# A change to a kernel

A Trainium2 kernel in raw Bass. Each change is traced through the code before it is run; then its result is given, and at the end why.

## The inputs

From the reference program:

~~~python
D_MODEL = 1024
BATCH = 1
SEQ = 512
DEPTH = 2
HEAD_DIM = 64
N_HEADS = 16
D_MIX = N_HEADS * HEAD_DIM
N_HEADS_A = 8
N_KV_A = 2
WINDOW = 128
N_HEADS_B = 4
MOBA_BLOCK = 256
MOBA_TOPK = 3
N_HEADS_C = 4
C_KV_LATENT = 128
N_IDX_HEADS = 4
IDX_DIM = 64
DSA_TOPK = 256
D_FF = 2816
N_BUCKETS = 32
MAX_DISTANCE = 128
RMS_EPS = 1e-6
Q_BLOCK = 128
A_Q = N_HEADS_A * HEAD_DIM
A_KV = N_KV_A * HEAD_DIM
B_QKV = N_HEADS_B * HEAD_DIM
C_Q = N_HEADS_C * HEAD_DIM
C_QIDX = N_IDX_HEADS * IDX_DIM
COL_SIZES = (A_Q, A_KV, A_KV, B_QKV, B_QKV, B_QKV, C_Q, C_KV_LATENT, C_QIDX, IDX_DIM, N_IDX_HEADS)
D_IN = A_Q + 2 * A_KV + 3 * B_QKV + C_Q + C_KV_LATENT + C_QIDX + IDX_DIM + N_IDX_HEADS
N_A_LAYERS = DEPTH // 2
N_B_LAYERS = DEPTH - N_A_LAYERS
A_HEADS = 8
A_HEAD_DIM = D_MODEL // A_HEADS // 2
B_HEADS = 16
B_HEAD_DIM = D_MODEL // B_HEADS
CONV_WIDTH = 3
SUBLN_EPS = 1e-5
NEG_INF = -1e30
_drawn_inputs = setup_inputs
def setup_inputs(seed=0):
    out = dict(first_inputs(seed))
    for name, value in second_inputs(seed + 1).items():
        if name != "x":
            out[name + "_2"] = value
    return out
def setup_inputs(seed=0):
    import zlib
    import numpy as np
    out = dict(_drawn_inputs(seed))
    spreads = {}
    factors = {'a_lam_q1_2': 3.794, 'a_lam_k1_2': 3.22, 'b_f_2': 25.896, 'b_norm_pre_2': 6.304}
    for name, (base, spread) in spreads.items():
        noise = np.random.default_rng([zlib.crc32(name.encode()), seed]).standard_normal(out[name].shape)
        drawn = base * np.exp(spread * noise) if base else spread * noise
        out[name] = __import__('jax').numpy.asarray(drawn.astype(out[name].dtype))
    for name, factor in factors.items():
        out[name] = (out[name] * factor).astype(out[name].dtype)
    return out
~~~

## The kernel

This version passes the check below. Parts that the changes do not touch are left out, as marked.

~~~python
import math
from contextlib import ExitStack
import numpy as np
import concourse.bass as bass
from concourse import mybir
T, D, F, P = 512, 1024, 2816, 128
DEPTH, HD = 2, 64
KT, NT = D // P, T // P
FB = F // P
HALVES = 2
FH = FB // HALVES
BUCKETS, MAX_DIST, WINDOW = 32, 128, 128
D_IN, D_KVF = 2244, 2064
HA, HB, HC, HI = 8, 4, 4, 4
TOPK = T // 4
SCALE = HD ** -0.5
# ... lines 17 to 20 left out
NEAR = 2 * P
SPAN = T + P
PACK = P * NT * (NT + 1) // 2
LAMBDA_INIT = 0.8 - 0.6 * math.exp(0.0)
QP, KA, KB, CKV, QI, KI, VA, VB = 0, 8, 9, 11, 12, 14, 15, 16
W_IN_COLS = {KA: 4, KB: 8, KB + 1: 9, CKV: 14, QI: 15, QI + 1: 16, KI: 17, VA: 5, VB: 10, VB + 1: 11} | {
# ... lines 27 to 32 stand in the diff
         "b_norm_pre_2", "b_norm_post_2", "ffn_norm_pre_2", "ffn_norm_post_2"]
GAIN_ROWS = {"ffn1_norm": 2, "mix_norm": 2, "ffn2_norm": 2, "ffn_norm_pre_2": 2, "ffn_norm_post_2": 2}
ALL_STAGES = ["ffn1_0", "mix_0", "ffn2_0", "ffn1_1", "mix_1", "ffn2_1", "final", "diff", "conv_0", "fox", "conv_1"]
def kind(name):
    return "ffn" if name[:3] == "ffn" else name.split("_")[0]
def off(i):
    return P * i * (i + 1) // 2
WIDE = dict(phases=[[(3, 0)], [(2, 0), (0, 3 * P)], [(1, 0)]], tiles=[slice(3, 4), slice(0, 3, 2), slice(1, 2)],
# ... lines 41 to 43 left out
NARROW = dict(phases=[[(3, 0), (2, NEAR)], [(1, 0), (0, NEAR)], []], tiles=[slice(2, 4), slice(0, 2), None],
# ... lines 45 to 78 left out
def program(nc, A, out, stages):
    f32, f32r = mybir.dt.float32, mybir.dt.float32r
    ALU, ACT, AX = mybir.AluOpType, mybir.ActivationFunctionType, mybir.AxisListType
    DS = bass.ds
    UNIT, BASE = [], {}
# ... lines 84 to 96 left out
    XT_USES = KT // 2
    pre_norms = [n for n in stages if n != "final"]
    PRE = {}
# ... lines 100 to 165 left out
    with ctx:
# ... lines 167 to 172 left out
        def put(name, shape, at=None, dt=f32):
            size = 4 * int(np.prod(shape[1:]))
            return nc.alloc_sbuf_tensor_at(name, shape, dt, offset=room(size) if at is None else at)
        def sem(name):
            return ctx.enter_context(nc.semaphore(name))
# ... lines 178 to 202 left out
        xtok, ytok = put("xtok", [P, NT, D], val_at), put("ytok", [P, NT, D], big_at)
# ... lines 204 to 249 left out
        gain_rows, gains = put("gain_rows", [P, P], turned_at), put("gains", [P, P])
# ... lines 251 to 265 left out
        tok_sum = put("tok_sum", [P, NT])
        tok_sq = put("tok_sq", [P, NT, D], big_at)
# ... lines 268 to 274 left out
        brow_d = [nc.dram_tensor(f"bias_rows{i}", [8, P, SPAN], f32, kind="Internal") for i in range(3)]
        brow_one = [nc.dram_tensor(f"bias_row{i}", [8, SPAN], f32, kind="Internal") for i in range(3)]
        bank = [ctx.enter_context(nc.psum_tensor(f"bank{i}", [P, T], f32)) for i in range(8)]
        FIRST = {BASE[n] + i: bank[3 + 2 * (i // 2) + (BASE[n] + i) % 2]
                 for n in stages if n != "final" for i in range(4 if kind(n) == "conv" else 2)}
        def result(c):
            return FIRST.get(c, bank[c % 2])
        STATB, OUT = bank[2], bank[7]
        HALF = [slice(0, T // 2), slice(T // 2, T)]
        STAT_HALF = [STATB[:, HALF[0]], OUT[:, HALF[1]]]
        EARLY_HALF = [bank[3], bank[4]]
        DOTS = [bank[3], bank[4], bank[5], bank[6]]
        TURN = [bank[5], bank[6]]
        Q_RING = 3
        PAIR_S = [bank[3], bank[4]]
        raw_full = [sem("raw_full0"), sem("raw_full1")]
# ... lines 291 to 297 stand in the diff
        tab_mm, tab_row, tab_dram, tab_back = sem("tab_mm"), sem("tab_row"), sem("tab_dram"), sem("tab_back")
        tab_one = sem("tab_one")
        ssq_ready, pool_step = sem("ssq_ready"), sem("pool_step")
        sq_ready, h_used = sem("sq_ready"), sem("h_used")
        tok_step, tok_spread = sem("tok_step"), sem("tok_spread")
        sum_ready, rms_ready, rstd_ready = sem("sum_ready"), sem("rms_ready"), sem("rstd_ready")
        t_ready, hhi_ready, h_ready = sem("t_ready"), sem("hhi_ready"), sem("h_ready")
# ... lines 305 to 330 left out
        def wait_evacuated(eng, c, j=0):
            eng.wait_ge(bank_free[c % 2], XT_USES + c // 2 + 1 + j)
# ... lines 333 to 373 left out
        gain_at, at = {}, 0
        for g in GAINS:
            for l in range(GAIN_ROWS.get(g, 1)):
                gain_at[g, l] = at
                at += KT
        def gain(name, l, k):
            return gains[:, gain_at[name, l] + k:gain_at[name, l] + k + 1]
# ... lines 381 to 389 left out
        out_units = {n: BASE[n] + len(UNITS[kind(n)]) - KT for n in stages}
        BEFORE = {b: a for a, b in NEXT.items()} | {stages[0]: None}
# ... lines 392 to 394 left out
        CONV_FF = {n: sum(FB for m in stages[:i] if kind(m) == "conv") for i, n in enumerate(stages)}
        def wait_x(eng, stage, k):
            if stage is None:
                eng.wait_ge(bank_free[k % 2], k // 2 + 1)
            elif stage in X_FIRST:
                eng.wait_ge(x_done, X_FIRST[stage] + k + 1)
            else:
                wait_evacuated(eng, out_units[stage] + k)
        FEW_AT = 4 * FB * 2 * DEPTH
        TABLE_OUT = [(bank[(5, 3, 4)[r]][:, 0:T], bank[6][:, P * r:P * (r + 1)]) for r in range(len(TABLES))]
        POOL_LOW = range(8, MIX_Q + NP + 2)
        ROUNDS = {5: 1, 6: 3, 7: 3, 8: 6, 9: 9, 10: 12, 11: 15}
        SLOT_ROUNDS = [18, 22, 26, 30, 34, 41, 48]
        def lead(stage):
            return 3 if stage in MIX else 2
        block = ctx.enter_context(nc.Block())
        @block.sync
        def _(sp):
            def load(c, src, j=None):
                nk, cols = UNIT[c]
                if c >= 2:
                    sp.wait_ge(lo_ready, c - 1 if j is None else c - 1 + 2 * j)
                elif j is not None:
                    sp.wait_ge(lo_ready, c + 1 + 2 * (j - 1))
                sp.dma_start(raw[c % 2][:, 0:nk, 0:cols], src).then_inc(raw_full[c % 2], 16)
            def kview(w, l):
                return w[l].rearrange("(k p) n -> p k n", p=P)
            def ff(name, up_a, up_b, down):
                for hf in range(HALVES):
                    c = BASE[name] + 30 * hf
                    first = hf * FH * P
                    with sp.Fori(1 if c == 0 else 0, FH) as j:
                        for s, w in enumerate((up_a, up_b)):
                            load(c + s, w[:, :, DS(first + P * j, P)], j)
                    c += 2 * FH
                    with sp.Fori(0, KT // 2) as j:
                        for s in range(2):
                            load(c + s, down[:, hf * FH:(hf + 1) * FH, DS(2 * P * j + P * s, P)], j)
            def columns(c, w, n):
# ... lines 434 to 447 stand in the diff
                taps = A["ffn_conv_w_2"][l].rearrange("c (j p) -> (c j) p", p=P)
                sp.dma_start(conv_rows[2 * l][0:4 * FB, :], taps[0:4 * FB, :]).then_inc(rows_in, 16)
                sp.dma_start(conv_rows[2 * l + 1][0:2 * FB, :], taps[4 * FB:6 * FB, :]).then_inc(rows_in, 16)
                sp.dma_start(conv_rows[2 * l + 1][2 * FB:4 * FB, :],
                              A["ffn_conv_b_2"][l].rearrange("(j p) -> j p", p=P)).then_inc(rows_in, 16)
            sp.dma_start(table[0:BUCKETS, :], A["rel_bias_table"]).then_inc(small_in, 16)
            sp.dma_start(table2[0:BUCKETS, :], A["rel_bias_2"]).then_inc(small_in, 16)
            sp.dma_start(onehot[0][:, :], A["onehot_causal"]).then_inc(small_in, 16)
            sp.dma_start(onehot[1][:, :], A["onehot_window"]).then_inc(small_in, 16)
            sp.dma_start(w_kvup[:, :, :], A["w_kv_up_c"].rearrange("l p n -> p l n")).then_inc(small_in, 16)
            sp.dma_start(sinks[:, :, :].rearrange("p l h -> p (l h)"),
                          A["attn_sinks"].rearrange("l h -> (l h)").partition_broadcast(P)).then_inc(small_in, 16)
            sp.dma_start(bf_col[FG_ROW:FG_ROW + 16, :],
                          A["b_f_2"].rearrange("(h a) -> h a", a=1)).then_inc(small_in, 16)
            for n, w in enumerate(("a_lam_q1_2", "a_lam_k1_2", "a_lam_q2_2", "a_lam_k2_2")):
                sp.dma_start(lam_in[:, n, :],
                              A[w].rearrange("l d -> (l d)").partition_broadcast(P)).then_inc(small_in, 16)
            for name in stages:
                l = int(name[-1]) if name[-1] in "01" else 0
                c = BASE[name]
                if kind(name) == "ffn":
                    w = name[:4]
                    ff(name, kview(A[w + "_w_gate"], l), kview(A[w + "_w_up"], l), kview(A[w + "_w_down"], l))
                elif kind(name) == "mix":
                    w = kview(A["w_in"], l)
# ... lines 473 to 490 left out
            for t in range(NT):
                sp.wait_ge(y_out, 2 * t + 2)
                sp.dma_start(out[0, P * t:P * (t + 1), :], ytok[:, t, :]).then_inc(stored, 16)
            sp.wait_ge(stored, 16 * NT)
        @block.gpsimd
        def _(pool):
            steps = [0]
            def chain(ins):
                steps[0] += 1
                ins.then_inc(pool_step, 1)
# ... lines 501 to 510 left out
            nc.gpsimd.memset(mean_p[:, :], 1.0 / P).then_inc(consts, 1)
            def sum_squares(wait_block, src, n=KT):
                for k in range(n):
# ... lines 514 to 518 left out
                    add = nc.gpsimd.tensor_tensor(ssq[:, :], ssq[:, :], psq[:, :], ALU.add)
# ... lines 520 to 533 left out
            def spread_bias(dst, r, width):
                src = bass.AP(brow_d[r].ap().tensor, T - 1 - (width - P), [[SPAN - 1, P], [P * SPAN, 8], [1, width]])
                pool.dma_start(dst, src).then_inc(tab_back, 16)
# ... lines 537 to 544 left out
            def pair_scale(stage, p):
                plan = PLAN[stage, p]
                for u, ph in enumerate(plan["used"]):
# ... lines 548 to 550 left out
                    for x in range(2):
                        n = 2 * p + x
                        g, job = JOB[stage] + n, softmax_job(stage, n)
                        for i, _ in plan["phases"][ph]:
                            if i in plan["pool_tiles"]:
                                tile = ring_of(stage)[n % 4][:, off(i):off(i) + keys(job, i)[1]]
                                ins = nc.gpsimd.tensor_scalar(tile, tile, recip[:, g % 4, i:i + 1], None, ALU.mult)
                        ins.then_inc(pn_ready, 1)
# ... lines 559 to 627 left out
        def _(act):
            def hi(c, j=0, also=None):
                if c >= len(UNIT):
                    return
                nk, cols = UNIT[c]
                if also is not None:
                    act.wait_ge(*also)
                if c >= 2:
                    act.wait_ge(mm_done, c - 1 + 2 * j)
                act.wait_ge(raw_full[c % 2], 16 * (c // 2 + 1) + 16 * j)
                nc.scalar.activation(w_hi[c % 2][:, 0:nk, 0:cols], raw[c % 2][:, 0:nk, 0:cols],
                                     ACT.Copy).then_inc(hi_ready, 1)
# ... lines 640 to 646 left out
            def h_high(name, k):
                g, l = PRE_GAIN[name]
                if name != "fox_q":
                    wait_x(act, BEFORE[name], k)
                if name in USED:
                    if k < KT - 1:
                        act.wait_ge(h_used, USED[name] + k + 1)
                    else:
                        act.wait_ge(mm_done, LAST_USE[name] + 1)
                nc.scalar.activation(h_hi[:, k, :], xres[:, k, :], ACT.Copy, scale=gain(g, l, k)).then_inc(hhi_ready, 1)
# ... lines 657 to 724 left out
            def gated_ff(name):
                for hf in range(HALVES):
                    c = BASE[name] + 30 * hf
                    def pair(j):
                        at, jj = (c + 2 * j, 0) if isinstance(j, int) else (c + 2, j - 1)
                        product = (bank_free[(c + 1) % 2], XT_USES + (c + 1) // 2 + 1 + j)
                        act.wait_ge(bank_free[c % 2], XT_USES + c // 2 + 1 + j)
# ... lines 732 to 788 left out
            def turn_value(stage, g, dst):
                act.wait_ge(vt_turned, VT_FIRST[stage] + g + 1)
                w = dst.shape[2]
                nc.scalar.activation(dst, TURN[g % 2][:, 0:NT * w].rearrange("p (b w) -> p b w", w=w),
                                     ACT.Copy).then_inc(vt_ready, 1)
            def pair_exps(stage, p, ph):
                plan = PLAN[stage, p]
                first = NT * (JOB[stage] + 2 * p) + plan["before"][ph]
                for j, (x, i, _) in enumerate(plan["pieces"][ph]):
# ... lines 798 to 803 left out
                    nc.scalar.activation(ring_of(stage)[n % 4][:, off(i):off(i) + w],
                                         BIASED2[kind(stage)][x][:, off(i):off(i) + w],
                                         ACT.Exp, bias=nmax[:, g % 4, i:i + 1], scale=-1.0,
                                         accum_out=psum_r[:, g % 4, i:i + 1]).then_inc(p_ready, 1)
                if plan["narrow"] and ph in plan["used"]:
                    act.wait_ge(sinkin_ready, HA * MIX[stage] + 2 * p + ph + 1)
                    both = sink_e[:, pair_rows(stage, p), plan["tiles"][ph]]
                    nc.scalar.activation(both, both, ACT.Exp).then_inc(sink_ready, 1)
            def pair_turned(stage, p, part):
                plan = PLAN[stage, p]
                for s in plan["parts"][part]:
# ... lines 815 to 820 left out
                    nc.scalar.activation(PROBS_T2[kind(stage)][x][:, at:at + w], TURN[s % 2][:, 0:w],
                                         ACT.Copy).then_inc(pt_even, 1)
            def pair_out(stage, p):
                act.wait_ge(pv_done, HEAD[stage] + 2 * p + 2)
                nc.scalar.activation(O_HI[kind(stage)][p], OUT[:, :], ACT.Copy).then_inc(ohi_ready, 1)
# ... lines 826 to 838 left out
            def head_out(v):
                act.wait_ge(pv_done, HEAD["diff"] + v + 1)
                nc.scalar.activation(proj[:, KT + v, :], OUT[:, :], ACT.Square).then_inc(o_sq, 1)
                nc.scalar.activation(proj[:, v, :], OUT[:, :], ACT.Copy).then_inc(o_sq, 1)
# ... lines 843 to 846 left out
            def sub_high(u):
                act.wait_ge(sub_norm, u + 1)
                nc.scalar.activation(O_HI["diff"][u], proj[:, u, :], ACT.Copy).then_inc(ohi_ready, 1)
            HIGH = {(5, 0): [0], (5, 1): [1], (6, 0): [2], (7, 1): [3], (7, 2): [4]}
            def head_slots(q0):
                for v in range(-1, KT):
                    if v >= 1:
                        head_out(v - 1)
                    for part in range(3):
# ... lines 856 to 859 left out
                        if part == 0 and v + 3 <= KT + 1:
                            hi(q0 + v + 3)
                        for u in HIGH.get((v, part), []):
                            sub_high(u)
                    if v in (3, 6):
                        sub_sqrt(0 if v == 3 else 1)
                head_out(KT - 1)
                sub_high(5)
# ... lines 868 to 889 stand in the diff
                                     scale=1.0 / D).then_inc(rms_ready, 1)
            def token_spread():
                act.wait_ge(sum_ready, 1)
                nc.scalar.activation(rstd[:, :], STATB[:, :], ACT.Copy).then_inc(rstd_ready, 1)
            def channel_rows():
                act.wait_ge(rows_turned, 1 + 2 * DEPTH)
                nc.scalar.activation(g_few[:, :], bank[7][:, FEW_AT:FEW_AT + DEPTH + 1], ACT.Copy).then_inc(rows_out, 1)
                for i in range(2 * DEPTH):
                    nc.scalar.activation(conv[:, i // 2, 2 * (i % 2):2 * (i % 2) + 2, :],
                                         bank[7][:, 4 * FB * i:4 * FB * (i + 1)].rearrange("p (c j) -> p c j", c=2),
                                         ACT.Copy).then_inc(rows_out, 1)
                for r, (_, _, heads) in enumerate(TABLES):
                    for a, w in ((0, T), (1, P)):
                        act.wait_ge(tab_mm, 2 * len(TABLES))
                        nc.scalar.activation(brow[r][0:heads, T * a:T * a + w], TABLE_OUT[r][a][0:heads, :],
                                             ACT.Copy).then_inc(tab_row, 1)
                act.wait_ge(lam_ready, 1)
                nc.scalar.activation(lam_e[:, :], lam_e[:, :], ACT.Exp).then_inc(lam_ready, 1)
            for name in stages:
                c = BASE[name]
                if name in CHAINED and name not in HALVED:
                    squared_input(name)
                if name == "final":
# ... lines 913 to 920 stand in the diff
                    token_spread()
                elif name in HALVED:
                    half_root(name, D, 1)
                else:
                    root(name, D)
                if name not in SQUARED:
                    hi(c + 3)
                if kind(name) == "ffn":
                    gated_ff(name)
                elif kind(name) == "mix":
                    l = MIX[name]
                    values = [v_win[:, :, :], v_blk[:, :, 0:P], v_blk[:, :, P:2 * P], v_sp[:, :, :]]
                    for i, cb in enumerate(W_IN_ORDER[0:MIX_Q + 1]):
                        if i >= 2:
                            hi(c + i + 2)
                        if cb in (KI, KA):
                            wait_evacuated(act, c + i)
                            if cb == KA:
                                nc.scalar.activation(k_swap[0:HD, :], proj[HD:P, KA, :], ACT.Copy)
                            nc.scalar.activation((k_idx if cb == KI else k_swap)[HD:P, :], proj[0:HD, cb, :],
                                                 ACT.Copy).then_inc(shifted, 1)
                        if cb == CKV:
                            wait_evacuated(act, c + i)
                            nc.scalar.activation(sq[0][:, :], proj[:, CKV, :], ACT.Square).then_inc(sq_ready, 1)
                        if i in (3, 4, 5):
# ... lines 946 to 950 left out
                            for h in range(HI):
                                ins = nc.scalar.activation(rel[:, h, 0:w], DOTS[h][:, 0:w], ACT.Relu, scale=SCALE)
                            ins.then_inc(rel_ready, 1)
# ... lines 954 to 957 left out
                        if i == 9:
# ... lines 959 to 961 left out
                            nc.scalar.activation(v_sp_t[HD:P, :], OUT[HD:P, :], ACT.Copy).then_inc(kv_ready, 1)
# ... lines 963 to 1001 left out
            for t in range(NT):
                for a in range(2):
                    act.wait_ge(y_turned, 2 * t + a + 1)
                    nc.scalar.activation(ytok[:, t, T * a:T * (a + 1)], bank[3 + 2 * (t % 2) + a][:, :],
                                         ACT.Copy).then_inc(y_out, 1)
        @block.vector
        def _(dve):
            steps = [0]
            def mark(ins):
                steps[0] += 1
                ins.then_inc(dve_step, 1)
                return steps[0]
            def chain(ins):
                dve.wait_ge(dve_step, mark(ins))
            def lo(c, j=0):
                if c >= len(UNIT):
                    return
                nk, cols = UNIT[c]
                dve.wait_ge(hi_ready, c + 1 + 2 * j)
                nc.vector.tensor_tensor(w_lo[c % 2][:, 0:nk, 0:cols], raw[c % 2][:, 0:nk, 0:cols],
                                        w_hi[c % 2][:, 0:nk, 0:cols].bitcast(f32), ALU.subtract).then_inc(lo_ready, 1)
# ... lines 1023 to 1027 left out
            def h_low(name, k):
                g, l = PRE_GAIN[name]
                dve.wait_ge(hhi_ready, KT * PRE[name] + k + 1)
                nc.vector.scalar_tensor_tensor(h_lo[:, k, :], xres[:, k, :], gain(g, l, k), h_hi[:, k, :].bitcast(f32),
                                               ALU.mult, ALU.subtract).then_inc(h_ready, 1)
            def half_low(name, k, half):
# ... lines 1034 to 1039 left out
                nc.vector.scalar_tensor_tensor(h_lo[:, k, tok], xres[:, k, tok], gain(g, l, k), h_hi[:, k, tok].bitcast(f32),
                                               ALU.mult, ALU.subtract).then_inc(h_ready if half else h_first, 1)
            def half_take(name, how, half, b):
# ... lines 1043 to 1050 left out
                if how == "set":
                    ins = nc.vector.tensor_scalar(at, got, 1.0, None, ALU.mult)
                else:
                    ins = nc.vector.tensor_tensor(at, got, at, ALU.add)
                ins.then_inc(bank_free[c % 2] if half else half_taken, 1)
# ... lines 1056 to 1099 left out
            def output_gemm(c, how, name, halves=False):
                def take(c, n, j=0):
# ... lines 1102 to 1104 left out
                    if how == "half":
                        ins = nc.vector.scalar_tensor_tensor(xres[:, DS(n, 1), :], got, 0.5, xres[:, DS(n, 1), :],
                                                             ALU.mult, ALU.add)
                    elif how == "add":
                        ins = nc.vector.tensor_tensor(xres[:, DS(n, 1), :], got, xres[:, DS(n, 1), :], ALU.add)
# ... lines 1110 to 1200 left out
            def index_scores(name, j):
# ... lines 1202 to 1206 left out
                for h in range(1, HI):
                    ins = nc.vector.scalar_tensor_tensor(dst, rel[:, h, 0:w], w_idx[:, t, h:h + 1], dst, ALU.mult, ALU.add)
# ... lines 1209 to 1223 left out
            def difference(v, upper):
                m, plan = 2 * (v % 2), PLAN["diff", v]
                a, b = PROBS["diff"][m:m + 2]
                tiles = range(NT // 2, NT) if upper else range(NT // 2)
# ... lines 1228 to 1232 left out
                for i in tiles:
                    ins = nc.vector.scalar_tensor_tensor(a[:, off(i):off(i + 1)], b[:, off(i):off(i + 1)],
                                                         recip[:, m + 1, i:i + 1], a[:, off(i):off(i + 1)], ALU.mult, ALU.add)
                if not upper:
                    ins.then_inc(pl_ready, 1)
# ... lines 1238 to 1259 left out
                    both = (slice(0, P), pair_rows(stage, p), plan["tiles"][ph])
# ... lines 1261 to 1263 left out
            def pair_sums(stage, p, ph):
# ... lines 1265 to 1267 left out
                both = (slice(0, P), pair_rows(stage, p), plan["tiles"][ph])
# ... lines 1269 to 1273 left out
                if ph in plan["dve"]:
                    dve.wait_ge(recip_ready, INVERTED[stage, p] + plan["used"].index(ph) + 1)
                    for x in range(2):
                        n = 2 * p + x
                        g = JOB[stage] + n
                        for i, _ in plan["phases"][ph]:
                            if i not in plan["pool_tiles"]:
                                tile = ring_of(stage)[n % 4][:, off(i):off(i) + keys(softmax_job(stage, n), i)[1]]
                                ins = nc.vector.tensor_scalar(tile, tile, recip[:, g % 4, i:i + 1], None, ALU.mult)
                        ins.then_inc(pl_ready, 1)
# ... lines 1284 to 1381 left out
                sub_low(5)
                sub_normalise(6)
                sub_normalise(7)
                sub_low(6)
                sub_low(7)
# ... lines 1387 to 1396 stand in the diff
                chain(nc.vector.reciprocal(tok_sum[:, :], tok_sum[:, :]))
                for t in range(NT):
                    ins = nc.vector.tensor_scalar(rms[:, P * t:P * (t + 1)], ident[:, :], tok_sum[:, t:t + 1], None, ALU.mult)
                ins.then_inc(tok_spread, 1)
            def small_values():
                dve.wait_ge(rows_out, 2 + 2 * DEPTH)
# ... lines 1403 to 1407 left out
                chain(nc.vector.tensor_tensor(lam_t[:, :, :], lam_in[:, 0:4:2, :], lam_in[:, 1:4:2, :], ALU.mult))
                nc.vector.reduce_sum(lam_e[:, :], lam_t[:, :, :], AX.X).then_inc(lam_ready, 1)
            def make_lambda():
                dve.wait_ge(lam_ready, 2)
                chain(nc.vector.tensor_tensor(nlam[:, :], lam_e[:, 1:2], lam_e[:, 0:1], ALU.subtract))
# ... lines 1413 to 1422 stand in the diff
                    dve.wait_ge(rstd_ready, 1)
                elif name in HALVED:
                    half_invert(name, 1)
                else:
                    invert(name)
                if name != "final" and name not in SQUARED:
                    lo(c + 3)
                if name == "final":
                    for k in range(KT + 1):
# ... lines 1432 to 1434 left out
                        if k and name in NEXT:
                            h_low(NEXT[name], k - 1)
# ... lines 1437 to 1439 left out
                elif kind(name) == "mix":
# ... lines 1441 to 1450 left out
                    for i, cb in enumerate(W_IN_ORDER[0:MIX_Q + 2]):
                        cols = slice(0, UNIT[c + i][1])
# ... lines 1453 to 1480 left out
                elif kind(name) == "fox":
                    z, e, u, cq, ck = (t[FG_ROW:FG_ROW + 16, :] for t in fgate)
                    for i in range(1 + 2 * KT):
# ... lines 1484 to 1512 left out
                        if i == 2 * KT - 1:
                            for k in range(KT):
                                h_low("fox_q", k)
# ... lines 1516 to 1523 left out
        def _(pe):
            def gemm(c, x_hi, x_lo, ready, count, j=0, release=False):
                b = c % 2
                nk, cols = UNIT[c]
                pe.wait_ge(lo_ready, c + 1 + 2 * j)
                if c - 2 not in FIRST:
                    pe.wait_ge(bank_free[b], XT_USES + c // 2 + j)
                for k in range(nk):
                    pe.wait_ge(ready, count + k + 1)
                    for n, (w, x) in enumerate(((w_hi, x_hi), (w_hi, x_lo), (w_lo, x_hi))):
                        mm = nc.tensor.matmul(result(c)[0:cols, :], w[b][:, k, 0:cols], x[k],
                                              start=(k == 0 and n == 0), stop=(k == nk - 1 and n == 2))
                    if release and k < nk - 1:
                        mm.then_inc(h_used, 1)
                mm.then_inc(mm_done, 1)
            def gemm_blocks(c, blocks, x_hi, x_lo, ready, count):
# ... lines 1540 to 1549 stand in the diff
            def gemm_both(c, count):
                for s in range(2):
                    pe.wait_ge(lo_ready, c + s + 1)
                    pe.wait_ge(bank_free[(c + s) % 2], XT_USES + (c + s) // 2)
                for k in range(KT):
                    pe.wait_ge(h_ready, count + k + 1)
                    for s in range(2):
                        b = (c + s) % 2
                        cols = UNIT[c + s][1]
                        for n, (w, x) in enumerate(((w_hi, h_hi), (w_hi, h_lo), (w_lo, h_hi))):
                            mm = nc.tensor.matmul(result(c + s)[0:cols, :], w[b][:, k, 0:cols], x[:, k, :],
                                                  start=(k == 0 and n == 0), stop=(k == KT - 1 and n == 2))
                        if k == KT - 1:
                            mm.then_inc(mm_done, 1)
            def gemm_two(c, x_hi, x_lo, ready, count):
                nk = UNIT[c][0]
                for s, blocks in ((0, range(nk - 1)), (1, range(nk // 2)), (0, [nk - 1]), (1, range(nk // 2, nk))):
                    u = c + s
                    if blocks[0] == 0:
                        pe.wait_ge(lo_ready, u + 1)
                        pe.wait_ge(bank_free[u % 2], XT_USES + u // 2)
                    for k in blocks:
                        pe.wait_ge(ready, count + k + 1)
                        for n, (w, x) in enumerate(((w_hi, x_hi), (w_hi, x_lo), (w_lo, x_hi))):
                            mm = nc.tensor.matmul(result(u)[:, :], w[u % 2][:, k, :], x[k],
                                                  start=(k == 0 and n == 0), stop=(k == nk - 1 and n == 2))
                    if blocks[-1] == nk - 1:
                        mm.then_inc(mm_done, 1)
            def gemm_halves(name, c, count):
# ... lines 1579 to 1582 left out
                for half, tok in enumerate(HALF):
                    for k in range(KT):
                        if half == 0:
                            pe.wait_ge(h_first, T_FIRST[before] + k + 1)
                        else:
                            pe.wait_ge(h_ready, count + k + 1)
                        for s in range(2):
                            b = (c + s) % 2
                            cols = UNIT[c + s][1]
                            for n, (w, x) in enumerate(((w_hi, h_hi), (w_hi, h_lo), (w_lo, h_hi))):
                                mm = nc.tensor.matmul(result(c + s)[0:cols, tok], w[b][:, k, 0:cols], x[:, k, tok],
                                                      start=(k == 0 and n == 0), stop=(k == KT - 1 and n == 2))
                            if half and k == KT - 1:
                                mm.then_inc(mm_done, 1)
                    half_stat(name, half, [SQUARES[name][:, k, tok] for k in range(KT)])
            def half_stat(event, half, blocks):
# ... lines 1599 to 1605 left out
                for k, b in enumerate(blocks):
# ... lines 1607 to 1610 left out
                    mm = nc.tensor.matmul(STAT_HALF[half], ones[:, :], b, start=(k == 0 and not summed),
                                          stop=(k == len(blocks) - 1))
                mm.then_inc(sum_ready if half else sum_first, 1)
            def finish(name, x_hi, x_lo, ready, count):
                c = out_units[name]
                nk = UNIT[c][0]
                if kind(name) == "conv":
                    gemm_two(c, x_hi, x_lo, ready, count)
                gemm_pairs(c, KT - 2, x_hi, x_lo, ready, count, first=1)
                for half, tok in enumerate(HALF):
                    for s in range(2):
# ... lines 1622 to 1624 left out
                        else:
                            pe.wait_ge(bank_free[u % 2], XT_USES + u // 2)
                        dst = bank[u % 2][:, tok] if half else EARLY_HALF[s][:, tok]
                        for k in range(nk):
                            pe.wait_ge(ready, count + k + 1)
                            for n, (w, x) in enumerate(((w_hi, x_hi), (w_hi, x_lo), (w_lo, x_hi))):
                                mm = nc.tensor.matmul(dst, w[u % 2][:, k, :], x[k][:, tok],
                                                      start=(k == 0 and n == 0), stop=(k == nk - 1 and n == 2))
                        mm.then_inc(mm_done if half else half_done, 1)
                        if (half, s) == (1, 0):
                            half_stat("post_" + name, 0, [b[:, HALF[0]] for b in sq_last])
                half_stat("post_" + name, 1, [b[:, HALF[1]] for b in sq_last])
            def first_units(name, c, count):
                if name in SQUARED:
# ... lines 1639 to 1646 stand in the diff
                    else:
                        gemm_both(c, count)
                        stat_of_squares(name, [SQUARES[name][:, k, :] for k in range(KT)])
                else:
                    gemm(c, H_HI, H_LO, h_ready, count)
                    stat_of_sums(name)
                    gemm(c + 1, H_HI, H_LO, h_ready, count)
            def gemm_pairs(c, n, x_hi, x_lo, ready, count, first=0):
                with pe.Fori(first, n // 2) as j:
                    for s in range(2):
                        gemm(c + 2 * first + s, x_hi, x_lo, ready, count, j - first if first else j)
# ... lines 1658 to 1664 left out
            def stat_of_squares(name, blocks):
                stat_free(name)
                for k, b in enumerate(blocks):
                    pe.wait_ge(sq_ready, SQ_FIRST[name] + k + 1)
                    mm = nc.tensor.matmul(STATB[:, :], ones[:, :], b, start=(k == 0), stop=(k == len(blocks) - 1))
                mm.then_inc(sum_ready, 1)
            def turn_value(stage, g, src, width, rows):
                if g >= 2:
                    pe.wait_ge(vt_ready, VT_FIRST[stage] + g - 1)
                for b in range(NT):
                    mm = nc.tensor.transpose(TURN[g % 2][:, width * b:width * (b + 1)], src[:, P * b:P * (b + 1)],
                                             ident[rows, rows])
                mm.then_inc(vt_turned, 1)
            def head_values_out(v):
# ... lines 1679 to 1682 left out
                for b in range(NT):
                    at = plan["slot_at"][b]
                    mm = nc.tensor.matmul(OUT[:, P * b:T], head_values("diff", v, b), probs_t[:, at:at + T - P * b],
                                          start=(b == 0), stop=(b == NT - 1))
                mm.then_inc(pv_done, 1)
            def sub_sums(u):
# ... lines 1689 to 1692 left out
                for t in range(NT):
                    mm = nc.tensor.matmul(STATB[:, t:t + 1], proj[:, KT + u, P * t:P * (t + 1)], mean_p[:, 0:1],
                                          start=True, stop=True)
                mm.then_inc(sub_sum, 1)
# ... lines 1697 to 1739 left out
            def pair_scores(stage, p, ph):
# ... lines 1741 to 1743 left out
                for i, at in part:
# ... lines 1745 to 1749 left out
                    for x, job in enumerate(jobs):
                        mm = nc.tensor.matmul(PAIR_S[x][:, at:at + w], job["q"][:, P * i:P * (i + 1)],
                                              job["k"][:, first:first + w], start=True, stop=alone)
                        if alone and i == part[-1][0]:
                            mm.then_inc(pair_ready, 1)
                    if alone:
                        continue
                    for x, job in enumerate(jobs):
                        if "decay" in job:
                            row, col = 32 * (job["decay"] % 4), job["decay"] // 4
                            mm = nc.tensor.matmul(PAIR_S[x][:, at:at + w], decay_q[row:row + 4, col, P * i:P * (i + 1)],
                                                  decay_k[row:row + 4, col, 0:w], start=False, stop=True,
                                                  tile_position=(row, 0))
                        else:
                            mm = nc.tensor.matmul(PAIR_S[x][:, at:at + w], ident_r[:, :], pen[:, off(i):off(i + 1)],
                                                  start=False, stop=True)
                        if i == part[-1][0]:
                            mm.then_inc(pair_ready, 1)
            def pair_turn(stage, p, part):
                plan = PLAN[stage, p]
                for s in plan["parts"][part]:
# ... lines 1771 to 1785 left out
                    for b in plan["groups"][n]:
                        for i in range(b, min(b + 2, NT) if plan["narrow"] else NT):
                            col, to = off(i) + P * b - keys(job, i)[0], plan["turn_at"][b] + P * (i - b)
                            mm = nc.tensor.transpose(TURN[s % 2][:, to:to + P],
                                                     ring_of(stage)[(2 * p + x) % 4][:, col:col + P], ident[:, :])
                    mm.then_inc(pt_turned, 1)
            def pair_values(stage, p):
# ... lines 1793 to 1800 left out
                for b in range(NT):
# ... lines 1802 to 1808 left out
                    for x in range(2):
                        mm = nc.tensor.matmul(OUT[HD * x:HD * (x + 1), to], head_values(stage, 2 * p + x, b),
                                              turned[x][:, at:at + to.stop - to.start], start=(b == 0),
                                              stop=(plan["narrow"] or b == NT - 1))
                        if b == NT - 1:
                            mm.then_inc(pv_done, 1)
# ... lines 1815 to 1820 left out
            def pair_slots(stage, q0, count):
                of_heads = (O_HI[kind(stage)], O_LO[kind(stage)], o_ready, OUTB[stage])
                for p in range(-1, NP):
                    for part in range(3):
# ... lines 1825 to 1830 left out
                        if p + lead(stage) < NP:
                            gemm_blocks(q0 + p + lead(stage), FILL[part], H_HI, H_LO, h_ready, count)
                        else:
                            s, blocks = LAST_FILL[lead(stage)][p][part]
                            gemm_blocks(q0 + NP + s, blocks, *of_heads)
                    if p == 0:
                        pe.wait_ge(vt_ready, VT_FIRST[stage] + (KT if stage == "fox" else 4))
                    if p >= 0:
                        pair_values(stage, p)
# ... lines 1840 to 1855 stand in the diff
                nc.tensor.transpose(bank[7][:, FEW_AT:FEW_AT + DEPTH + 1], few_rows[:, :],
                                    ident[0:DEPTH + 1, 0:DEPTH + 1]).then_inc(rows_turned, 1)
                for i in range(2 * DEPTH):
                    nc.tensor.transpose(bank[7][:, 4 * FB * i:4 * FB * (i + 1)], conv_rows[i][:, :],
                                        ident[0:4 * FB, 0:4 * FB]).then_inc(rows_turned, 1)
                pe.wait_ge(small_in, 16 * N_SMALL)
                for r, (tab, hot, heads) in enumerate(TABLES):
# ... lines 1863 to 1865 left out
            H_HI, H_LO, A_HI, A_LO = ([t[:, k, :] for k in range(n)]
                                      for t, n in ((h_hi, KT), (h_lo, KT), (act_hi, FH), (act_lo, FH)))
            for name in stages:
                c = BASE[name]
                if name == "final":
                    stat_of_sums(name)
                    continue
                h0 = KT * PRE[name]
                if kind(name) in ("ffn", "conv"):
# ... lines 1875 to 1881 stand in the diff
                                gemm(c + 5, H_HI, H_LO, h_ready, h0)
                        first = 0 if hf else 3 if kind(name) == "conv" else 2
                        gemm_pairs(c + 30 * hf, 2 * FH, H_HI, H_LO, h_ready, h0, first=first)
                        if hf and name in CHAINED:
                            finish(name, A_HI, A_LO, act_ready, FF[name] + FH * hf)
                        elif name == stages[0] and hf == 0:
                            gemm(c + 2 * FH, A_HI, A_LO, act_ready, FF[name])
                            channel_rows()
                            gemm(c + 2 * FH + 1, A_HI, A_LO, act_ready, FF[name])
# ... lines 1891 to 1896 left out
                elif kind(name) == "mix":
                    l = MIX[name]
                    first_units(name, c, h0)
                    every = slice(0, P)
                    for i in range(2, MIX_Q + 2):
                        gemm(c + i, H_HI, H_LO, h_ready, h0)
                        if i == 3:
                            wait_evacuated(pe, c)
                            pe.wait_ge(shifted, 2 * l + 1)
                            for t in range(1, NT):
                                mm = nc.tensor.transpose(OUT[:, HI * (t - 1):HI * t], proj[HD:KI_COLS, KI, P * t:P * (t + 1)],
                                                         ident[HD:KI_COLS, HD:KI_COLS])
                            mm.then_inc(idxw_turned, 1)
                            wait_evacuated(pe, c + 2)
                        if 3 <= i <= 5:
# ... lines 1912 to 1915 left out
                            for h in range(HI):
                                r = HD * (h % 2)
                                mm = nc.tensor.matmul(DOTS[h][:, 0:w], proj[r:r + HD, QI + h // 2, P * t:P * (t + 1)],
                                                      proj[0:HD, KI, 0:w] if r == 0 else k_idx[HD:P, 0:w],
                                                      start=True, stop=True)
                            mm.then_inc(dots_ready, 1)
# ... lines 1922 to 1964 left out
            for t in range(NT):
                for a in range(2):
                    if t >= 2:
                        pe.wait_ge(y_out, 2 * (t - 2) + a + 1)
                    for k in range(4 * a, 4 * a + 4):
                        if stages[-1] in CHAINED and t < NT // 2:
                            pe.wait_ge(x_first, T_FIRST[stages[-1]] + k + 1)
                        else:
                            wait_x(pe, stages[-1], k)
                        mm = nc.tensor.transpose(bank[3 + 2 * (t % 2) + a][:, P * (k % 4):P * (k % 4 + 1)],
                                                 xres[:, k, P * t:P * (t + 1)], ident[:, :])
                    mm.then_inc(y_turned, 1)
# ... lines 1977 to 1996 left out
~~~

## The check

Each version is built for the chip and then run in the instruction-level simulator with its race detector on. The run must end, and the outputs must be finite and agree with the reference within bounds. A version can fail by a data race, a semaphore race, a deadlock, NaN or inf, wrong values, a read of memory that it has not written, or a refusal by the build. The simulator fills memory that was never written with NaN and refuses most reads of bytes that still belong to an earlier tile. The race detector takes semaphore waits and drains, with what follows from them, as order. Queue order serves between TensorE's matmuls and transposes, except in the row-tile case below; on another engine it does not order a compute instruction's write after an earlier compute instruction's read, whatever the distance. It also counts as data races, when nothing orders them, two engines on one PSUM bank and 32-partition quadrant, reads included; two matmuls from different row tiles of one tiling mode into one bank and quadrant; and two Pool instructions in which different Q7 cores both read or both write the same 16 partitions, the cores being counted from each operand's start partition. A wait on an engine's compute instruction covers its earlier compute instructions. Most reads of SBUF or PSUM bytes last written under another tensor's name are refused, padding included.

## Change 1, to the kernel above

~~~diff
--- before.py
+++ after.py
@@ -27,6 +27,7 @@
     QP + p: b for p, b in enumerate((0, 1, 2, 3, 6, 7, 12, 13))}
 W_IN_ORDER = [KI, QI, QI + 1, CKV, KA, VA, VB, VB + 1, KB, KB + 1] + [QP + p for p in range(8)]
 MIX_Q = 10
+X_PARTS = 4
 KI_COLS = D_IN - W_IN_COLS[KI] * P
 FG_ROW, FG_COLS = 96, 112
 GAINS = ["ffn1_norm", "mix_norm", "ffn2_norm", "final_norm", "a_norm_pre_2", "a_norm_post_2", "kv_norm_2",
@@ -291,7 +292,8 @@
         hi_ready, lo_ready = sem("hi_ready"), sem("lo_ready")
         mm_done = sem("mm_done")
         bank_free = [sem("bank_free0"), sem("bank_free1")]
-        consts, x_in, x_turned = sem("consts"), sem("x_in"), sem("x_turned")
+        consts, x_turned = sem("consts"), sem("x_turned")
+        x_in = [sem(f"x_in{a}") for a in range(X_PARTS)]
         gains_in, rows_in, gains_turned, rows_turned, rows_out = (
             sem("gains_in"), sem("rows_in"), sem("gains_turned"), sem("rows_turned"), sem("rows_out"))
         small_in = sem("small_in")
@@ -434,14 +436,12 @@
                 with sp.Fori(0, n // 2) as j:
                     for s in range(2):
                         load(c + s, w[:, :, DS(P * s + 2 * P * j, P)], j)
-            sp.dma_start(xtok[:, :, :], A["x"][0].rearrange("(t p) d -> p t d", p=P)).then_inc(x_in, 16)
-            load(0, kview(A["ffn1_w_gate"], 0)[:, :, 0:P])
+            for a in range(X_PARTS):
+                cols = slice(D // X_PARTS * a, D // X_PARTS * (a + 1))
+                sp.dma_start(xtok[:, :, cols], A["x"][0][:, cols].rearrange("(t p) d -> p t d", p=P)).then_inc(x_in[a], 16)
+                if a == 0:
+                    load(0, kview(A["ffn1_w_gate"], 0)[:, :, 0:P])
             load(1, kview(A["ffn1_w_up"], 0)[:, :, 0:P])
-            for n, g in enumerate(GAINS):
-                rows = GAIN_ROWS.get(g, 1) * KT
-                src = A[g].rearrange("l (k p) -> (l k) p", p=P) if len(A[g].shape) == 2 else \
-                    A[g].rearrange("(k p) -> k p", p=P)
-                sp.dma_start(gain_rows[gain_at[g, 0]:gain_at[g, 0] + rows, :], src).then_inc(gains_in, 16)
             sp.dma_start(few_rows[0:DEPTH, :], A["kv_norm_c"]).then_inc(rows_in, 16)
             sp.dma_start(few_rows[DEPTH:DEPTH + 1, :], A["a_subln_2"]).then_inc(rows_in, 16)
             for l in range(DEPTH):
@@ -868,22 +868,32 @@
                 sub_sqrt(2)
                 sub_high(6)
                 sub_high(7)
+            for n, g in enumerate(GAINS):
+                rows = GAIN_ROWS.get(g, 1) * KT
+                src = A[g].rearrange("l (k p) -> (l k) p", p=P) if len(A[g].shape) == 2 else \
+                    A[g].rearrange("(k p) -> k p", p=P)
+                act.dma_start(gain_rows[gain_at[g, 0]:gain_at[g, 0] + rows, :], src).then_inc(gains_in, 16)
             for k in range(0, KT, 2):
+                if k == 0:
+                    act.wait_ge(gains_turned, 1)
+                    nc.scalar.activation(gains[:, :], bank[5][:, 0:P], ACT.Copy).then_inc(rows_out, 1)
                 act.wait_ge(x_turned, k + 1)
                 nc.scalar.activation(xres[:, k, :], bank[0][:, :], ACT.Copy).then_inc(bank_free[0], 1)
-                if k == 2:
+                if k == 0:
+                    act.wait_ge(rows_out, 1)
+                h_high(stages[0], k)
+                h_high(stages[0], k + 1)
+                if k == 0:
                     hi(0)
-            act.wait_ge(gains_turned, 1)
-            nc.scalar.activation(gains[:, :], bank[5][:, 0:P], ACT.Copy).then_inc(rows_out, 1)
-            act.wait_ge(rows_out, 1)
-            for k in range(KT):
-                h_high(stages[0], k)
             hi(1)
+            def token_squares(tiles):
+                for landed in x_in:
+                    act.wait_ge(landed, 16)
+                for t in tiles:
+                    ins = nc.scalar.activation(tok_sq[:, t, :], xtok[:, t, :], ACT.Square, accum_out=tok_sum[:, t:t + 1])
+                return ins
             def token_root():
-                act.wait_ge(x_in, 16)
-                for t in range(NT):
-                    ins = nc.scalar.activation(tok_sq[:, t, :], xtok[:, t, :], ACT.Square, accum_out=tok_sum[:, t:t + 1])
-                ins.then_inc(tok_step, 1)
+                token_squares(range(2, NT)).then_inc(tok_step, 1)
                 nc.scalar.activation(spare[:, :], eps_c[:, :], ACT.Sqrt)
                 act.wait_ge(tok_step, 1)
                 nc.scalar.activation(tok_sum[:, :], tok_sum[:, :], ACT.Sqrt, bias=eps_c[:, 0:1],
@@ -913,8 +923,10 @@
                     root(name, D)
                     continue
                 if name == stages[0]:
+                    token_squares(range(2))
+                hi(c + 2)
+                if name == stages[0]:
                     token_root()
-                hi(c + 2)
                 if name in SQUARED:
                     hi(c + 3)
                 if name == stages[0]:
@@ -1387,10 +1399,12 @@
             for k in range(1, KT, 2):
                 dve.wait_ge(x_turned, k + 1)
                 nc.vector.tensor_copy(xres[:, k, :], bank[1][:, :]).then_inc(bank_free[1], 1)
-                if k == 3:
+                if k == 1:
+                    dve.wait_ge(rows_out, 1)
+                h_low(stages[0], k - 1)
+                h_low(stages[0], k)
+                if k == 1:
                     lo(0)
-            for k in range(KT):
-                h_low(stages[0], k)
             lo(1)
             def token_diag():
                 dve.wait_ge(rms_ready, 1)
@@ -1413,10 +1427,10 @@
                 chain(nc.vector.tensor_scalar(nlam[:, :], nlam[:, :], -LAMBDA_INIT, None, ALU.add))
             for name in stages:
                 c = BASE[name]
-                if name == stages[0]:
-                    token_diag()
                 if name != "final":
                     lo(c + 2)
+                    if name == stages[0]:
+                        token_diag()
                     if name in SQUARED:
                         lo(c + 3)
                 if name == stages[0]:
@@ -1540,10 +1554,11 @@
                 for k in blocks:
                     if k == 0:
                         pe.wait_ge(lo_ready, c + 1)
-                        pe.wait_ge(bank_free[c % 2], XT_USES + c // 2)
+                        if c not in FIRST:
+                            pe.wait_ge(bank_free[c % 2], XT_USES + c // 2)
                     pe.wait_ge(ready, count + k + 1)
                     for n, (w, x) in enumerate(((w_hi, x_hi), (w_hi, x_lo), (w_lo, x_hi))):
-                        mm = nc.tensor.matmul(bank[c % 2][:, :], w[c % 2][:, k, :], x[k],
+                        mm = nc.tensor.matmul(result(c)[:, :], w[c % 2][:, k, :], x[k],
                                               start=(k == 0 and n == 0), stop=(k == KT - 1 and n == 2))
                     if k == KT - 1:
                         mm.then_inc(mm_done, 1)
@@ -1639,8 +1654,13 @@
                     if name in HALVED:
                         gemm_halves(name, c, count)
                     elif name == stages[0]:
-                        gemm(c, H_HI, H_LO, h_ready, count)
+                        for k in range(4, KT):
+                            if k % 2 == 0:
+                                turn_input(k)
+                                turn_input(k + 1)
+                            gemm_blocks(c, range(2 * k - 8, 2 * k - 6), H_HI, H_LO, h_ready, count)
                         gemm(c + 1, H_HI, H_LO, h_ready, count)
+                        gemm(c + 2, H_HI, H_LO, h_ready, count)
                         pe.wait_ge(tok_spread, 1)
                         nc.tensor.matmul(STATB[:, :], ones[:, :], rms[:, :],
                                          start=True, stop=True).then_inc(sum_ready, 1)
@@ -1840,16 +1860,18 @@
                 gemm_blocks(q0 + NP + 1, range(5, 7), *of_heads)
                 gemm_blocks(q0 + NP, range(7, KT), *of_heads)
                 gemm_blocks(q0 + NP + 1, range(7, KT), *of_heads)
-            pe.wait_ge(consts, 1)
-            pe.wait_ge(x_in, 16)
-            for k in range(KT):
+            def turn_input(k):
+                pe.wait_ge(x_in[k // (KT // X_PARTS)], 16)
                 if k >= 2:
                     pe.wait_ge(bank_free[k % 2], k // 2)
                 for t in range(NT):
                     mm = nc.tensor.transpose(bank[k % 2][:, P * t:P * (t + 1)], xtok[:, t, P * k:P * (k + 1)], ident[:, :])
                 mm.then_inc(x_turned, 1)
+            pe.wait_ge(consts, 1)
             pe.wait_ge(gains_in, 16 * len(GAINS))
             nc.tensor.transpose(bank[5][:, 0:P], gain_rows[:, :], ident[:, :]).then_inc(gains_turned, 1)
+            for k in range(4):
+                turn_input(k)
             def channel_rows():
                 pe.wait_ge(rows_in, 16 * N_ROWS)
                 pe.wait_ge(rows_out, 1)
@@ -1875,7 +1897,8 @@
                     for hf in range(HALVES):
                         if hf == 0:
                             first_units(name, c, h0)
-                            gemm(c + 2, H_HI, H_LO, h_ready, h0)
+                            if name != stages[0]:
+                                gemm(c + 2, H_HI, H_LO, h_ready, h0)
                             gemm(c + 3, H_HI, H_LO, h_ready, h0)
                             if kind(name) == "conv":
                                 gemm(c + 4, H_HI, H_LO, h_ready, h0)
~~~

### Trace

1. Inventory, in diff order.
 - Constants and semaphores: `X_PARTS = 4`; `x_in` becomes four semaphores.
 - SP: x load cut into four column parts of `xtok`, `load(0)` after the first; the gain loads leave this queue.
 - ACT: gain loads into `gain_rows` (`gains_in`); `gains` copy from bank[5], `xres` copies from bank[0], `h_high` and `hi(0)` interleaved; `token_squares` split 2+2 around `hi(c + 2)`.
 - DVE: copies from bank[1], new `rows_out` wait, `h_low` and `lo(0)` interleaved; `lo(c + 2)` ahead of `token_diag`.
 - PE: `gemm_blocks` uses `result(c)` and waits on `bank_free` only for `c not in FIRST`; unit 0 runs in blocks between transposes; `gemm(c + 2)` moves before the token statistic; the gain transpose goes first, then `turn_input(0..3)`; the later `gemm(c + 2)` is skipped for the first stage.

2. x parts. Part a covers columns 256a to 256a+255 of all four token tiles. `turn_input(k)` reads columns 128k to 128k+127 and waits `x_in[k // 2]` ≥ 16: k=0,1 use part 0, k=4 uses part 2, k=7 uses part 3. Each semaphore has one DMA, so 16 means that all of it landed; the Trainium skill's DMA page advises one semaphore per transfer in flight. `token_squares` waits on all four parts.

3. Gain loads on ACT. The rows are 5·2·8 + 6·8 = 128, filling `gain_rows`; PE waits for 16·11, the total of the eleven DMAs. The skill's DMA page names ACT as an HWDGE issuer and the transfers neither cast nor accumulate, so they are legal there. ACT issues them before it blocks on `gains_turned`, so PE's wait can be met.

4. First trips. PE waits `consts` and `gains_in`, transposes the gains into bank[5], then turns k=0 and 1 into banks 0 and 1. k=2 waits `bank_free[0]` ≥ 1, k=3 waits `bank_free[1]` ≥ 1.
 ACT at k=0 copies `gains` (`rows_out` 1), waits `x_turned` ≥ 1, copies `xres[0]` (`bank_free[0]` 1), and waits `rows_out` ≥ 1 before its first use of `gains` as scale. `h_high(0)` waits `bank_free[0]` ≥ 1; `h_high(1)` waits `bank_free[1]` ≥ 1, which DVE gives after `x_turned` ≥ 2.
 DVE then waits `rows_out` ≥ 1, and `h_low(0)` and `h_low(1)` wait `hhi_ready` ≥ 1 and 2. Those waits also cover ACT's `xres[0]` copy. `lo(0)` waits `hi_ready` ≥ 1 from `hi(0)`, which needs only the load of unit 0. Nothing here waits backwards.

5. Is the new DVE wait on `rows_out` ambiguous? Every increment is on ACT, and the second one follows `rows_turned` in `channel_rows`, which PE reaches only after GEMMs that consumed DVE's `h_ready`. The wait at 1 can be met only by the gains copy.

6. Middle trip. ACT at k=2 copies bank[0] (`bank_free[0]` 2); `h_high(3)` needs `bank_free[1]` ≥ 2, from DVE's k=3 copy after `lo(0)`. PE at k=4 in `first_units` calls `turn_input(4)` (`bank_free[0]` ≥ 2) and `turn_input(5)` (`bank_free[1]` ≥ 2), then blocks 0 and 1 of unit 0, which need `lo_ready` ≥ 1 and `h_ready` ≥ 2. At k=5 blocks 2 and 3 run, needing `h_ready` ≥ 4, from the copies of k=2 and 3, already turned. At k=6 inputs 6 and 7 are turned (counts ≥ 3, from copies of 4 and 5), then blocks 4 and 5. At k=7 blocks 6 and 7 need `h_ready` ≥ 8. No block needs an input that PE turns later, so no cycle forms.

7. Where does unit 0 accumulate? `FIRST` maps units 0 and 1 of the ffn stage to bank[3] and bank[4]. Bank[3] receives blocks 0 to 7 with `start` at k=0 only; the interleaved transposes go to banks 0 and 1. The PSUM page limits a `first_mm` clear to its own bank, so the partial sum survives. Bank[3] has no earlier user in the printed start-up. The old `gemm` also used `result(c)`, so its evacuator reads the same bank.

8. Lost wait: the old `gemm(0)` waited `bank_free[0]` ≥ 4; `gemm_blocks` now skips it, and `gemm(2)` skips its own because unit 0 is in `FIRST`. Could unit 2 write bank[0] while ACT still copies k=6? ACT issues the k=6 copy, then `h_high(6)` waits `bank_free[0]` ≥ 4, then `h_high(7)` raises `hhi_ready` to 8; DVE's `h_low(7)` waits for that and raises `h_ready` to 8; PE waits `h_ready` ≥ 8 in unit 0's block 7. The copy is therefore finished before unit 2 starts. For bank[1], `gemm(1)` still waits `bank_free[1]` ≥ 4, because −1 is not in `FIRST`.

9. Other callers of `gemm_blocks`. The printed calls use `q0 + ...`, query or output units; `FIRST` holds only the first two units of a stage, or four for conv. Outside `FIRST` both the destination and the wait reduce to the old text. The value of `q0` is in left-out lines, but those units were already written to `bank[c % 2]`, and the changed lines leave that the same for them.

10. Token statistic. ACT squares tiles 0 and 1, then `hi(2)` waits `mm_done` ≥ 1 and `raw_full[0]` ≥ 32. SP's load of unit 2 waits `lo_ready` ≥ 1; both are reachable. `token_root` squares tiles 2 and 3, incrementing `tok_step`; its wait at 1 also covers the earlier two squares, so the in-place square root sees all four columns. DVE performs `lo(2)` (`hi_ready` ≥ 3), then `token_diag` on `rms_ready`; ACT's `hi(2)` precedes `token_root`, matching that order.

11. PE then runs units 1 and 2 and waits `tok_spread`. `gemm(2)` needs `lo_ready` ≥ 3, which DVE gives before it waits for `rms_ready`. `hi(3)` needs `mm_done` ≥ 2, and unit 3 follows the statistic. Nobody on that path needs `sum_ready` first: `token_spread` comes after `hi(3)`. Unit 2 runs once, because the later call is guarded by `name != stages[0]`, and `gemm_pairs` starts at unit 4.

12. Removed lines and constants. The single PE wait for `x_in` is replaced per part; the `consts` wait still precedes every use of `ident`. ACT's and DVE's uses of `eps_c` and `ident` remain downstream of PE's work, as before. `tok_sq` is still written by ACT before `gated_ff`; its other tenants at `big_at` are mostly in left-out lines, and no printed move puts one earlier. The matrix-wide slices `w[c % 2][:, k, :]` are filled by 128-column units.

13. Weighing. No fault was found. The riskiest new access is unit 2's write to bank[0] without a `bank_free` wait; it is closed by `pe.wait_ge(ready, count + k + 1)` at k=7 through `hhi_ready`. The forecast is a pass, with the remaining doubt in left-out lines.

Verdict before the run: it passes the check (chance of passing: 87 in 100).

### Result

The version passed the check. It also gave the right result on a Trainium2 chip.

## Why change 1 passed

A near version failed with a semaphore race:

~~~text
SemaphoreRace: PE (I-9796) waits for semaphore $108 x_in >= 16, which can be met by SP (I-171) (incremented it to 16) and also by SP (I-175) (incremented it to 64): on hardware the wait may pass after either.
~~~

From that version to this one:

~~~diff
--- before.py
+++ after.py
@@ -28,4 +28,5 @@
 W_IN_ORDER = [KI, QI, QI + 1, CKV, KA, VA, VB, VB + 1, KB, KB + 1] + [QP + p for p in range(8)]
 MIX_Q = 10
+X_PARTS = 4
 KI_COLS = D_IN - W_IN_COLS[KI] * P
 FG_ROW, FG_COLS = 96, 112
@@ -292,5 +293,6 @@
         mm_done = sem("mm_done")
         bank_free = [sem("bank_free0"), sem("bank_free1")]
-        consts, x_in, x_turned = sem("consts"), sem("x_in"), sem("x_turned")
+        consts, x_turned = sem("consts"), sem("x_turned")
+        x_in = [sem(f"x_in{a}") for a in range(X_PARTS)]
         gains_in, rows_in, gains_turned, rows_turned, rows_out = (
             sem("gains_in"), sem("rows_in"), sem("gains_turned"), sem("rows_turned"), sem("rows_out"))
@@ -401,5 +403,4 @@
             else:
                 wait_evacuated(eng, out_units[stage] + k)
-        X_PARTS = 4
         FEW_AT = 4 * FB * 2 * DEPTH
         TABLE_OUT = [(bank[(5, 3, 4)[r]][:, 0:T], bank[6][:, P * r:P * (r + 1)]) for r in range(len(TABLES))]
@@ -438,5 +439,5 @@
             for a in range(X_PARTS):
                 cols = slice(D // X_PARTS * a, D // X_PARTS * (a + 1))
-                sp.dma_start(xtok[:, :, cols], A["x"][0][:, cols].rearrange("(t p) d -> p t d", p=P)).then_inc(x_in, 16)
+                sp.dma_start(xtok[:, :, cols], A["x"][0][:, cols].rearrange("(t p) d -> p t d", p=P)).then_inc(x_in[a], 16)
                 if a == 0:
                     load(0, kview(A["ffn1_w_gate"], 0)[:, :, 0:P])
@@ -887,5 +888,6 @@
             hi(1)
             def token_squares(tiles):
-                act.wait_ge(x_in, 16 * X_PARTS)
+                for landed in x_in:
+                    act.wait_ge(landed, 16)
                 for t in tiles:
                     ins = nc.scalar.activation(tok_sq[:, t, :], xtok[:, t, :], ACT.Square, accum_out=tok_sum[:, t:t + 1])
@@ -1860,5 +1862,5 @@
                 gemm_blocks(q0 + NP + 1, range(7, KT), *of_heads)
             def turn_input(k):
-                pe.wait_ge(x_in, 16 * (k // (KT // X_PARTS) + 1))
+                pe.wait_ge(x_in[k // (KT // X_PARTS)], 16)
                 if k >= 2:
                     pe.wait_ge(bank_free[k % 2], k // 2)
~~~

The easiest place to break is the input split into four transfers. `sp.dma_start(xtok[:, :, cols], ...).then_inc(x_in[a], 16)` gives each part its own semaphore, and `turn_input` waits `x_in[k // (KT // X_PARTS)]` for 16, so k=0 and 1 wait for part 0 and k=6 and 7 for part 3. Each semaphore has one producer, so 16 can only mean that this part has landed.

The near version raised one `x_in` from all four loads and waited for `16 * (k // (KT // X_PARTS) + 1)`. Its message says that PE's wait for 16 can be met by SP (I-171), which made it 16, and also by SP (I-175), which made it 64, the total of four parts. The count does not say which part landed.

The deciding rule is in the message, and the Trainium skill's DMA page agrees: transfers spread over engines that finish independently, so a later transfer's completions can fill an earlier one's count, and a transfer that is waited for apart from others in flight with it needs its own semaphore. `token_squares` needs every part and now waits on each semaphore for 16; its old wait for the full 64 was not the one named. The passing version also gave the right result on the chip.

The trace in hindsight. Step 2 decided it: one DMA per part semaphore, so 16 means that part landed, with the skill page's advice named. It is the very line that separates the two versions. Recounting gives 128 gain rows from 11 loads, `bank_free` thresholds 1, 2 and 3 for the turned inputs, and 4 for the dropped wait, as written. Step 8's chain through `hhi_ready` and `h_ready` holds, and the pass agrees with it. Step 9 relied on left-out lines for `q0`, step 12 for the other tenants at `big_at`, and step 7 on the printed start-up for bank[3]; the pass settles these for the checker, and the chip run returned the right result.

To carry over. When one load is split into several transfers in flight, check that any wait for fewer than all of them is on a semaphore that no other transfer increments unless it is ordered after the wait or after the increments that the wait counts, since a count shared by unordered transfers does not tell which part landed.
